# A change to a kernel

A Trainium2 kernel in Tile. Each change is traced through the code before it is run; then its result is given, and at the end why.

## The inputs

From the reference program:

~~~python
D_MODEL = 2048
BATCH = 1
SEQ = 256
DEPTH = 2
HEAD_DIM = 128
N_HEADS_BRANCH = 4
BRANCH_WIDTH = N_HEADS_BRANCH * HEAD_DIM
N_BRANCHES = 4
MIX_WIDTH = N_BRANCHES * BRANCH_WIDTH
MLA_Q_RANK = 384
MLA_KV_RANK = 256
MLA_NOPE = 128
MLA_ROPE = 64
MLA_V = 128
ROPE_THETA = 10000.0
DILATED_PATTERNS = ((128, 1), (512, 4), (2048, 16))
IDX_HEADS = 16
IDX_DIM = 64
TOPK_MAX = 256
DIFF_QK_DIM = HEAD_DIM // 2
REL_BUCKETS = 32
REL_MAX_DIST = 2048
N_BIAS_HEADS = 3 * N_HEADS_BRANCH
Q_BLOCK = 128
NORM_EPS = 1e-6
NEG_INF = -1e30
IN_SPLITS = (
    ("a_cq", MLA_Q_RANK), ("a_ckv", MLA_KV_RANK), ("a_krope", MLA_ROPE),
    ("b_q", BRANCH_WIDTH), ("b_k", BRANCH_WIDTH), ("b_v", BRANCH_WIDTH),
    ("c_q", BRANCH_WIDTH), ("c_k", BRANCH_WIDTH), ("c_v", BRANCH_WIDTH),
    ("c_qidx", IDX_HEADS * IDX_DIM), ("c_kidx", IDX_DIM), ("c_widx", IDX_HEADS),
    ("d_q", BRANCH_WIDTH), ("d_k", BRANCH_WIDTH), ("d_v", BRANCH_WIDTH),
    ("gate", MIX_WIDTH),
)
def setup_inputs(seed: int = 0) -> dict:
    key = jax.random.key(seed)
    ks = jax.random.split(key, 20)
    f32 = jnp.float32
    def nrm(k, shape, s):
        return jax.random.normal(k, shape, f32) * s
    def gain(k, shape):
        return 1.0 + 0.05 * jax.random.normal(k, shape, f32)
    return {
        "x": nrm(ks[0], (BATCH, SEQ, D_MODEL), 1.0),
        "c": nrm(ks[1], (BATCH, D_MODEL), 1.0),
        "w_ada": nrm(ks[2], (DEPTH, D_MODEL, 3 * D_MODEL), 0.5 * D_MODEL ** -0.5),
        "b_ada": nrm(ks[3], (DEPTH, 3 * D_MODEL), 0.02),
        "g_pre": gain(ks[4], (DEPTH, D_MODEL)),
        "g_post": gain(ks[5], (DEPTH, D_MODEL)),
        "w_in": nrm(ks[6], (DEPTH, D_MODEL, IN_WIDTH), D_MODEL ** -0.5),
        "g_q_a": gain(ks[7], (DEPTH, MLA_Q_RANK)),
        "w_uq_a": nrm(ks[8], (DEPTH, MLA_Q_RANK, N_HEADS_BRANCH * (MLA_NOPE + MLA_ROPE)), MLA_Q_RANK ** -0.5),
        "g_kv_a": gain(ks[9], (DEPTH, MLA_KV_RANK)),
        "w_ukv_a": nrm(ks[10], (DEPTH, MLA_KV_RANK, N_HEADS_BRANCH * (MLA_NOPE + MLA_V)), MLA_KV_RANK ** -0.5),
        "lam_q1": nrm(ks[11], (DEPTH, DIFF_QK_DIM), 0.1),
        "lam_k1": nrm(ks[12], (DEPTH, DIFF_QK_DIM), 0.1),
        "lam_q2": nrm(ks[13], (DEPTH, DIFF_QK_DIM), 0.1),
        "lam_k2": nrm(ks[14], (DEPTH, DIFF_QK_DIM), 0.1),
        "g_sub_d": gain(ks[15], (DEPTH, HEAD_DIM)),
        "w_out": nrm(ks[16], (DEPTH, MIX_WIDTH, D_MODEL), MIX_WIDTH ** -0.5),
        "rel_bias": nrm(ks[17], (REL_BUCKETS, N_BIAS_HEADS), 0.5),
    }
def setup_inputs(seed=0):
    import zlib
    import numpy as np
    out = dict(_drawn_inputs(seed))
    spreads = {}
    factors = {'g_q_a': 8.0,
     'g_kv_a': 6.258,
     'lam_q1': 3.455,
     'lam_k1': 3.439,
     'lam_q2': 4.1,
     'lam_k2': 4.663,
     'g_sub_d': 3.466}
    for name, (base, spread) in spreads.items():
        noise = np.random.default_rng([zlib.crc32(name.encode()), seed]).standard_normal(out[name].shape)
        drawn = base * np.exp(spread * noise) if base else spread * noise
        out[name] = __import__('jax').numpy.asarray(drawn.astype(out[name].dtype))
    for name, factor in factors.items():
        out[name] = (out[name] * factor).astype(out[name].dtype)
    return out
~~~

## The kernel

This version passes the check below.

~~~python
import math
from contextlib import ExitStack
import concourse.bass as bass
import concourse.tile as tile
from concourse import mybir
from concourse._compat import with_exitstack
F32 = mybir.dt.float32
F32R = mybir.dt.float32r
AF = mybir.ActivationFunctionType
ALU = mybir.AluOpType
AX = mybir.AxisListType
P = 128
D = 2048
S = 256
T = S // P
KT = D // P
KQ = 4
NL = 2
NH = 4
EPS = 1e-6
NEG = -1e30
MARK = -3e38
QR = 384
GW0 = QR + 16
GW1 = 384
(IDX0, IDX1, B_Q, B_K, B_V, C_Q, C_K, C_V, D_Q, D_K, D_V, GATE) = range(12)
LAT_Q, LAT_KV = -2, -1
C_ID, C_COS, C_SIN, C_MASK, C_HOT, C_ADD, C_END = (0, 128, 384, 640, 896, 1280, 1664)
PACE = {"open": 0, "phase1": 1.75, "phase": 1.7, "last": 1.25, "gate0": 0.5, "gate1": 1.75, "gate2": 1.75, "gate3": 1.75, "d": 1.0, "out": 1.0, "next": 1}
UNIT = {"b": 2, "early": 0, "a": 1, "c": 0, "d": 2}
PRIO = {"b": 0, "a": 50, "c": 50, "d": 0}
ORDER = ["X1ca2x03", "Xcax1203"]
LEAD = "bd"
EXTRA = 2
PACK = [0, 1]
PHASES = [[[0], [1], [2, 3], [4, 5], [6, 7]], [[0, 1, 2, 3], [4, 5, 6, 7]]]
UPTO = [[None, None, (0, 3), (0, 5), (0, 7)], [None, (1, 7)]]
HEAD = 4
K2 = KT // 2
NORM_ACT = 1
LATE = 6
OWN3 = 1
UNITS_OF = 12
SM_PAR, SM_LAM, SM_END = 16, 196, 708
N_PAR = 90
@with_exitstack
def trunk(ctx: ExitStack, tc: tile.TileContext, a):
    nc = tc.nc
    pool = lambda name, bufs=1, **kw: ctx.enter_context(tc.tile_pool(name=name, bufs=bufs, **kw))
    const = pool("const")
    big = pool("big")
    hp = pool("hp")
    lay = pool("lay")
    qkv = pool("qkv", 2)
    work = pool("work", 4)
    small = pool("small", 4)
    rawp = pool("rawp", 8)
    splp = pool("splp", 3)
    dram = pool("dram", 1, space=bass.MemoryType.DRAM)
    psm = pool("psm", 4, space=bass.MemoryType.PSUM)
    psa = pool("psa", 3, space=bass.MemoryType.PSUM)
    psd = pool("psd", 1, space=bass.MemoryType.PSUM)
    cst = const.tile([P, C_HOT], F32, name="cst")
    sml = const.tile([P, SM_LAM], F32, name="sml")
    nc.sync.dma_start(sml, a["small"][:, 0:SM_LAM])
    c_sb = sml[:, 0:KT]
    xt = [big.tile([P, 4, S], F32, name=f"big{q}") for q in range(KQ)]
    for q in range(KQ):
        nc.sync.dma_start(xt[q], a["xt"][:, 4 * q:4 * q + 4, :])
    nc.scalar.dma_start(cst[:, 0:P], a["cst"][:, 0:P])
    ident = cst[:, C_ID:C_ID + P]
    mhalf = const.tile([P, 8], F32, name="mhalf")
    nc.vector.memset(mhalf, -0.5)
    ones = const.tile([P, P], F32, name="ones")
    nc.vector.memset(ones, 1.0)
    def rsqrt_mean(out, ssq, n, w):
        ms = small.tile([P, 8], F32, name="ms")
        nc.vector.tensor_scalar(ms[:, :w], ssq, 1.0 / n, EPS, op0=ALU.mult, op1=ALU.add)
        nc.gpsimd.tensor_tensor(out, ms[:, :w], mhalf[:, :w], op=ALU.pow)
    sc = const.tile([P, KT], F32, name="sc")
    crep = lay.tile([P, 12 * S], F32, name="strip")[:, 0:32 * KT].rearrange("p (k r) -> p k r", r=32)
    nc.scalar.activation(sc, c_sb, AF.Tanh, scale=0.5)
    nc.vector.scalar_tensor_tensor(sc, sc, 1.0, c_sb, op0=ALU.add, op1=ALU.mult)
    nc.vector.tensor_scalar(sc, sc, 0.5, None, op0=ALU.mult)
    nc.vector.tensor_copy(crep, sc.unsqueeze(2).to_broadcast([P, KT, 32]))
    scb = const.tile([P, D], F32, name="scb")
    def make_row():
        row = a["c_row"]
        nc.gpsimd.dma_start(scb, bass.AP(tensor=row.tensor, offset=row.offset, ap=[[0, P], [1, D]]))
        for q in range(4):
            v = scb[:, 512 * q:512 * (q + 1)]
            th = work.tile([P, 512], F32, name="wk")
            nc.scalar.activation(th, v, AF.Tanh, scale=0.5)
            nc.vector.scalar_tensor_tensor(v, th, 1.0, v, op0=ALU.add, op1=ALU.mult)
    class Ada:
        def __init__(self):
            self.todo, self.loaded = [], []
            self.ps = self.part = None
            self.due = 0.0
            self.pace = self.unit = 0
            self.behind = None
        def load(self):
            li, u, n = self.todo.pop(0)
            w = rawp.tile([P, 1024], F32, name="raw")
            nc.sync.dma_start(w, a["w_ada"][UNITS_OF * li + u - 2, n])
            self.loaded.append((li, u, n, w))
        def sum(self):
            while self.loaded:
                li, u, n, w = self.loaded.pop(0)
                if n == 0:
                    self.part = small.tile([P, 8], F32, name="part")
                with tc.issue_after(self.behind):
                    nc.vector.scalar_tensor_tensor(w, w, 0.5, scb[:, 1024 * (n % 2):1024 * (n % 2 + 1)],
                                                   op0=ALU.mult, op1=ALU.mult, accum_out=self.part[:, n:n + 1])
                if n == 7:
                    self.finish(layers[li], li, u)
        def columns(self, lhs, w, last, n):
            for q in range(4):
                nc.tensor.matmul(self.ps[32 * q:32 * q + 32, 0:n], lhs, w[:, n * q:n * (q + 1)],
                                 start=not self.started, stop=last, tile_position=(0, 32 * q))
            self.started = True
        def opening(self, L, k2):
            for c in range(K2):
                yield
                if c == 0:
                    self.ps, self.started = psd.tile([P, 512], F32, name="ada_ps"), False
                w = rawp.tile([P, 1024], F32, name="raw")
                nc.sync.dma_start(w, a["w_ada0"][k2, c])
                for j in range(2):
                    self.columns(crep[:, 2 * c + j, :], w[:, 512 * j:512 * (j + 1)], 2 * c + j == KT - 1, 128)
            sb = work.tile([P, 512], F32, name="wk")
            nc.vector.transpose(sb[:, 0:128], self.ps[:, 0:128])
            v = sb[:, 0:128].rearrange("p (k r) -> p k r", r=32)[:, :, 0]
            self.modulation(L, k2, v[:, 0:2], v[:, 2:4])
            yield
        def modulation(self, L, k2, shift, scale):
            if k2 == 0:
                L.shift = lay.tile([P, KT], F32, name="shift", bufs=2)
                L.gain = lay.tile([P, KT], F32, name="gain", bufs=2)
            ks = slice(2 * k2, 2 * k2 + 2)
            nc.vector.tensor_add(L.shift[:, ks], shift, L.par[:, 2 * k2:2 * k2 + 2])
            g = L.gain[:, ks]
            nc.vector.scalar_tensor_tensor(g, scale, 1.0, L.par[:, 16 + 2 * k2:18 + 2 * k2],
                                           op0=ALU.add, op1=ALU.add)
            nc.vector.tensor_mul(g, g, L.par[:, 32 + 2 * k2:34 + 2 * k2])
        def finish(self, L, li, u):
            v = small.tile([P, 4], F32, name="parts")
            nc.vector.tensor_add(v, self.part[:, 0:8:2], self.part[:, 1:8:2])
            if u < K2:
                self.modulation(L, u, v[:, 0:2], v[:, 2:4])
            else:
                h, j = (u - K2) // 2, (u - K2) % 2
                if j == 0:
                    self.gate = small.tile([P, 8], F32, name="gcol", bufs=2)
                gc = self.gate[:, 4 * j:4 * j + 4]
                c0 = 54 + 4 * (u - K2)
                nc.vector.tensor_add(gc, v, L.par[:, c0:c0 + 4])
                nc.vector.tensor_mul(gc, gc, L.par[:, c0 + 16:c0 + 20])
                if j == 1:
                    L.row[h] = row = dram.tile([8, P], F32, name=f"row{li}{h}")
                    nc.gpsimd.dma_start(bass.AP(tensor=row.tensor, offset=row.offset, ap=[[1, P], [P, 8]]), self.gate)
        def stage(self, name, unit):
            self.pace, self.unit = PACE[name], unit
        def add(self, li, u):
            self.todo += [(li, u, n) for n in range(8)]
        def run(self, pace):
            self.sum()
            self.due += pace
            while self.due >= 1 and self.todo and self.todo[0][:2] <= self.limit:
                self.due -= 1
                self.load()
        def until(self, li, u):
            self.sum()
            while self.todo and self.todo[0][:2] <= (li, u):
                self.load()
                if len(self.loaded) == 2:
                    self.sum()
            self.sum()
            self.due = 0.0
    ada = Ada()
    class Layer:
        def __init__(self):
            self.row = [None, None]
            self.xt = None
            self.mix = [None] * 4
        def mixed(self, g):
            if self.mix[g] is None:
                lead = "abcd".index(self.lead)
                self.mix[g] = big.tile([P, 4, S], F32, name=f"big{3 if g == lead else lead if g == 3 else g}")
            return self.mix[g]
        def cols(self, t, c, w):
            return self.x[t][c // 1024][:, c % 1024:c % 1024 + w]
    layers = [Layer() for _ in range(NL)]
    def load_small(li):
        L = layers[li]
        lam = work.tile([P, 4, 64], F32, name="wk")
        nc.gpsimd.dma_start(lam, a["small"][:, SM_LAM + 256 * li:SM_LAM + 256 * (li + 1)])
        pr = lam[:, 0::2, :]
        nc.vector.tensor_mul(pr, pr, lam[:, 1::2, :])
        sm = small.tile([P, 2], F32, name="lamsm")
        nc.vector.tensor_reduce(sm, pr, axis=AX.X, op=ALU.add)
        nc.scalar.activation(sm, sm, AF.Exp)
        L.lam = lay.tile([P, 1], F32, name="lamv", bufs=2)
        lam_init = 0.8 - 0.6 * math.exp(-0.3 * li)
        nc.vector.scalar_tensor_tensor(L.lam, sm[:, 1:2], lam_init, sm[:, 0:1],
                                       op0=ALU.subtract, op1=ALU.subtract)
        L.gsub = lay.tile([P, 2], F32, name="gsub", bufs=2)
        for j in range(2):
            nc.vector.tensor_scalar(L.gsub[:, j:j + 1], L.par[:, 53:54], (1.0 - lam_init) / (1 + j), None, op0=ALU.mult)
    strip = None
    def make_strip():
        nonlocal strip
        strip = lay.tile([P, 12, S], F32, name="strip")
        hot = work.tile([P, 512], F32, name="wk")[0:32, 0:384]
        nc.gpsimd.dma_start(hot, a["cst"][0:32, C_HOT:C_ADD])
        addm = work.tile([P, 512], F32, name="wk")[0:12, 0:384]
        nc.gpsimd.dma_start(addm, a["cst"][0:12, C_ADD:C_END])
        rb = small.tile([32, 12], F32, name="rb", bufs=1)
        nc.gpsimd.dma_start(rb, a["rel_bias"])
        lp = psa.tile([P, 512], F32, name="att")[0:12, 0:384]
        nc.tensor.matmul(lp, rb, hot, start=True, stop=True)
        line = work.tile([P, 512], F32, name="wk")[0:12, 0:384]
        nc.vector.tensor_add(line, lp, addm)
        ld = dram.tile([12, 384], F32, name="line")
        nc.gpsimd.dma_start(ld, line)
        nc.gpsimd.dma_start(strip, bass.AP(tensor=ld.tensor, offset=ld.offset + 1, ap=[[1, P], [384, 12], [1, S]]))
    def strip_of(h0, nh, t):
        return strip[:, h0:h0 + nh, 0:P * (t + 1)][:, :, ::-1]
    def bank():
        return psm.tile([P, 512], F32, name="main")
    def split(src, w, to=None):
        hi, lo = to or (splp.tile([P, 1024], F32R, name=n)[:, :w] for n in ("whi", "wlo"))
        nc.scalar.copy(hi, src)
        ada.behind = nc.vector.tensor_sub(lo, src, hi).ins
        return hi, lo
    def weights(src, w, k2s, own=()):
        left = len(k2s)
        for k2 in k2s:
            raw = rawp.tile([P, 1024], F32, name="raw")[:, :2 * w]
            nc.sync.dma_start(raw, src[k2 // 2][:, 2 * w * (k2 % 2):2 * w * (k2 % 2 + 1)])
            hi, lo = (v.rearrange("p (a b) -> p a b", a=2) for v in split(raw, 2 * w, own[-left] if left <= len(own) else None))
            left -= 1
            for i in range(2):
                yield 2 * k2 + i, hi, lo, i
            if k2 % 2 or len(k2s) == 1:
                ada.run(ada.pace)
    def mm3(out, sh, sl, mh, ml, first, last):
        kw = dict(skip_group_check=True)
        nc.tensor.matmul(out, sh, mh, start=first, stop=False, **kw)
        nc.tensor.matmul(out, sh, ml, start=False, stop=False, **kw)
        nc.tensor.matmul(out, sl, mh, start=False, stop=last, **kw)
    class Act:
        def __init__(self):
            self.h = [hp.tile([P, 4, S], F32R, name=f"act_hi{q}") for q in range(KQ)]
            self.l = [hp.tile([P, 4, S], F32R, name=f"act_lo{q}") for q in range(KQ)]
        def at(self, kt, ts=slice(0, S)):
            return self.h[kt // 4][:, kt % 4, ts], self.l[kt // 4][:, kt % 4, ts]
    def tok_major(act, src, w, k2s, extra=0, ps=None, span=None, late=0, own=()):
        if ps is None:
            ps = [bank(), bank()]
        k0, k1 = span or (2 * k2s[0], 2 * k2s[-1] + 1)
        def tokens(t, kt, wh, wl, i):
            ah, al = act.at(kt, slice(t * P, (t + 1) * P))
            mm3(ps[t][:, 0:w], ah, al, wh[:, i, 0:w], wl[:, i, 0:w], kt == k0, kt == k1)
        held = []
        for n, (kt, wh, wl, i) in enumerate(weights(src, w + extra, k2s, own)):
            if n >= KT - late:
                held.append((kt, wh, wl, i))
                tokens(0, *held[-1])
                continue
            for t in range(T):
                tokens(t, kt, wh, wl, i)
            if extra:
                mm3(ps[0][0:extra, 256:512], wh[:, i, w:w + extra], wl[:, i, w:w + extra],
                    *act.at(kt), False, kt == k1)
        for x in held:
            tokens(1, *x)
        return ps
    def feat_major(act, src, k2s):
        ps = [bank(), bank()]
        k0, k1 = 2 * k2s[0], 2 * k2s[-1] + 1
        for kt, wh, wl, i in weights(src, 512, k2s):
            for m in range(4):
                ms = slice(m * P, (m + 1) * P)
                mm3(ps[m // 2][:, m % 2 * S:(m % 2 + 1) * S], wh[:, i, ms], wl[:, i, ms], *act.at(kt), kt == k0 and m % 2 == 0, kt == k1)
        return ps
    def latent(L, g, k2s, **kw):
        if g == LAT_Q:
            return tok_major(L.act, a["w_g0"][L.li], GW0, k2s, **kw)
        return tok_major(L.act, a["w_g1"][L.li], 256, k2s, GW1 - 256, **kw)
    def project(L, g, k2s, old=None):
        if g in (LAT_Q, LAT_KV):
            ps = latent(L, g, k2s)
        elif g in (B_V, C_V, D_V):
            ps = tok_major(L.act, a["w_g"][L.li, g], 512, k2s)
        else:
            ps = feat_major(L.act, a["w_g"][L.li, g], k2s)
        put(L, g, ps, k2s[0] > 0, old)
    def put(L, g, ps, add, old=None):
        dst = L.dest[g]
        for t, w in enumerate({LAT_Q: (GW0, GW0), LAT_KV: (512, 256)}.get(g, (512, 512))):
            d = dst[t] if g == LAT_KV else dst[:, t, :]
            if add:
                nc.vector.tensor_add(d, d if old is None else old[:, t, :], ps[t][:, :w])
            else:
                nc.scalar.copy(d, ps[t][:, :w])
    def norm_row(L, t):
        ssp = small.tile([P, 4], F32, name="ssp")
        jk = bank()
        for h in range(4):
            nc.scalar.activation(jk, L.cols(t, 512 * h, 512), AF.Square, accum_out=ssp[:, h:h + 1])
        ss = small.tile([P, 1], F32, name="ss")
        nc.vector.tensor_reduce(ss, ssp, axis=AX.X, op=ALU.add)
        rms_row(L, t, ss)
    def norm_rows_of_turned(L):
        acc = work.tile([P, 2, S], F32, name="on", bufs=1)
        for k2 in range(K2):
            sq = work.tile([P, 2, S], F32, name="wk") if k2 else acc
            nc.scalar.activation(sq, L.xt[k2 // 2][:, 2 * (k2 % 2):2 * (k2 % 2) + 2, :], AF.Square)
            if k2:
                nc.vector.tensor_add(acc, acc, sq)
        rs = []
        for t in range(T):
            rs.append(bank()[:, 0:1])
            for j in range(2):
                nc.tensor.matmul(rs[t], acc[:, j, t * P:(t + 1) * P], ones[:, 0:1], start=j == 0, stop=j == 1)
        yield
        for t in range(T):
            rms_row(L, t, rs[t])
        yield
    def rms_row(L, t, ss):
        rstd = small.tile([P, 1], F32, name="rstd")
        rsqrt_mean(rstd, ss, D, 1)
        if t == 0:
            L.rrow = lay.tile([P, S], F32, name="rrow")
        dg = work.tile([P, 512], F32, name="wk")[:, 0:P]
        nc.vector.tensor_scalar(dg, ident, rstd, None, op0=ALU.mult)
        rp = bank()[:, 0:P]
        nc.tensor.matmul(rp, ones, dg, start=True, stop=True)
        nc.scalar.copy(L.rrow[:, t * P:(t + 1) * P], rp)
    def turned(L, k2):
        tp = psa.tile([P, 2, S], F32, name="att")
        for t in range(T):
            for j in range(2):
                kt = 2 * k2 + j
                nc.tensor.transpose(tp[:, j, t * P:(t + 1) * P], L.cols(t, kt * P, P), ident)
        return tp
    def modulated(L, k2):
        if L.xt is not None:
            tp = L.xt[k2 // 2][:, 2 * (k2 % 2):2 * (k2 % 2) + 2, :]
        else:
            tp = L.tp.pop(0) if L.tp else turned(L, k2)
        full = work.tile([P, 2, S], F32, name="wk")
        for j in range(2):
            kt = 2 * k2 + j
            f, shift = full[:, j, :], L.shift[:, kt:kt + 1]
            hi, lo = L.act.at(kt)
            nc.vector.scalar_tensor_tensor(f, tp[:, j, :], L.gain[:, kt:kt + 1], L.rrow,
                                           op0=ALU.mult, op1=ALU.mult)
            nc.scalar.activation(hi, f, AF.Identity, bias=shift)
            done = nc.vector.scalar_tensor_tensor(lo, f, shift, hi, op0=ALU.add, op1=ALU.subtract)
        ada.behind = done.ins
    UNITS = ((0, (0, 1, 2, 3)), (1, (0, 1)), (1, (2, 3)))
    def scaled(out, src, by):
        if NORM_ACT:
            nc.scalar.activation(out, src, AF.Copy, scale=by)
        else:
            nc.vector.tensor_scalar(out, src, by, None, op0=ALU.mult)
    def exps(lg, nh, sw):
        mx = small.tile([P, 4], F32, name="mx", bufs=8)
        sm = small.tile([P, 4], F32, name="sm", bufs=8)
        nc.vector.tensor_reduce(mx[:, :nh], lg, axis=AX.X, op=ALU.max)
        nc.vector.tensor_scalar(mx[:, :nh], mx[:, :nh], -1.0, None, op0=ALU.mult)
        for i in range(nh):
            nc.scalar.activation(lg[:, i, :], lg[:, i, :], AF.Exp, bias=mx[:, i:i + 1],
                                 accum_out=sm[:, i:i + 1])
        return sm
    def transposed(pr):
        tp = psa.tile([P, 512], F32, name="att")
        for b in range(4):
            nc.tensor.transpose(tp[:, b * P:(b + 1) * P], pr[:, b * P:(b + 1) * P], ident)
        pt = work.tile([P, 512], F32, name="pt", bufs=2)
        nc.scalar.copy(pt, tp)
        return pt
    def attention(L, qk, v, scale, bias, base, gated=False):
        units = []
        for (t, heads), lgt in zip(UNITS, L.spare):
            ada.run(ada.unit)
            nh, sw = len(heads), P * (t + 1)
            ps = psa.tile([P, 512], F32, name="att")
            lv = ps.rearrange("p (h s) -> p h s", h=nh)
            qk(lv, t, heads, sw)
            lg = lgt.rearrange("p (h s) -> p h s", h=nh)
            nc.vector.scalar_tensor_tensor(lg, lv, scale, bias(t, heads), op0=ALU.mult, op1=ALU.add)
            units.append((t, heads, nh, sw, lgt, lg))
        for t, heads, nh, sw, lgt, lg in units:
            sm = exps(lg, nh, sw)
            rc = small.tile([P, 4], F32, name="rc")
            nc.vector.reciprocal(rc[:, :nh], sm[:, :nh])
            for i in range(nh):
                scaled(lg[:, i, :], lg[:, i, :], rc[:, i:i + 1])
            pt = transposed(lgt)
            po = psa.tile([P, 512], F32, name="att")
            for i, h in enumerate(heads):
                for st in range(t + 1):
                    b = i * (t + 1) + st
                    nc.tensor.matmul(po[:, i * P:(i + 1) * P], v[:, st, h * P:(h + 1) * P],
                                     pt[:, b * P:(b + 1) * P], start=st == 0, stop=st == t)
            m = L.mixed(base)[:, heads[0]:heads[0] + nh, t * P:(t + 1) * P]
            ov = po[:, 0:nh * P].rearrange("p (h s) -> p h s", h=nh)
            if gated:
                nc.vector.scalar_tensor_tensor(m, ov, 0.5, m, op0=ALU.mult, op1=ALU.mult)
            else:
                nc.scalar.copy(m, ov)
    def strip_bias(h0):
        def bias(t, heads):
            return strip_of(h0 + heads[0], len(heads), t)
        return bias
    def plain_qk(q, k):
        def qk(lv, t, heads, sw):
            for i, h in enumerate(heads):
                nc.tensor.matmul(lv[:, i, :], q[:, h, t * P:(t + 1) * P], k[:, h, 0:sw], start=True, stop=True)
        return qk
    def swapped(dst, src, n):
        for b in range(0, n, 32):
            nc.scalar.copy(dst[b:b + 32], src[b ^ 32:(b ^ 32) + 32])
    def rope(dsts, plain, swap, n):
        tmp = work.tile([P, 512], F32, name="wk")
        nc.vector.tensor_mul(tmp[:n, 0:256], swap, cst[:n, C_SIN:C_SIN + S])
        nc.vector.tensor_mul(tmp[:n, 256:512], plain, cst[:n, C_COS:C_COS + S])
        for dst in dsts:
            nc.vector.tensor_add(dst, tmp[:n, 0:256], tmp[:n, 256:512])
    def latents(L):
        L.lat = (qkv.tile([P, 5, S], F32R, name="lat_hi", bufs=1), qkv.tile([P, 5, S], F32R, name="lat_lo", bufs=1))
        L.kidx = qkv.tile([P, S], F32, name="kidx", bufs=1)
        L.wid = qkv.tile([P, T, 16], F32, name="wid", bufs=1)
        L.kr = qkv.tile([P, 2, S], F32, name="kr", bufs=1)
        nc.gpsimd.memset(L.kr, 0.0)
        lq, lkv = L.dest[LAT_Q], L.dest[LAT_KV]
        nc.vector.tensor_scalar(L.wid, lq[:, :, QR:GW0], 1.0 / 32.0, None, op0=ALU.mult)
        for src, w, k0, g0 in (((lq[:, 0, :], lq[:, 1, :]), QR, 0, 48), (lkv, 256, 3, 51)):
            n = w // P
            ss = small.tile([P, 2], F32, name="ss")
            rstd = small.tile([P, 2], F32, name="rstd")
            for t in range(T):
                jk = work.tile([P, 512], F32, name="wk")
                nc.scalar.activation(jk[:, :w], src[t][:, 0:w], AF.Square, accum_out=ss[:, t:t + 1])
            rsqrt_mean(rstd, ss, w, 2)
            for t in range(T):
                xt = work.tile([P, 512], F32, name="wk")
                nc.vector.tensor_scalar(xt[:, :w], src[t][:, 0:w], rstd[:, t:t + 1], None, op0=ALU.mult)
                tp = psa.tile([P, 512], F32, name="att")
                for j in range(n):
                    nc.tensor.transpose(tp[:, j * P:(j + 1) * P], xt[:, j * P:(j + 1) * P], ident)
                for j in range(n):
                    hi, lo = (v[:, k0 + j, t * P:(t + 1) * P] for v in L.lat)
                    src_j, g = tp[:, j * P:(j + 1) * P], L.par[:, g0 + j:g0 + j + 1]
                    nc.scalar.activation(hi, src_j, AF.Copy, scale=g)
                    nc.vector.scalar_tensor_tensor(lo, src_j, g, hi, op0=ALU.mult, op1=ALU.subtract)
        e0 = lkv[0][:, 256:512]
        for r in range(2):
            nc.vector.tensor_copy(L.kidx[64 * r:64 * r + 64, :], e0[64:P, :])
        if PACK[L.li]:
            kk = big.tile([P, 2, 512], F32R, name="big2")
            L.kparts = kk[:, 0, 0:S], kk[:, 1, 0:S]
            nc.scalar.copy(L.kparts[0], L.kidx)
            nc.vector.tensor_sub(L.kparts[1], L.kidx, L.kparts[0])
        sw = work.tile([P, 512], F32, name="wk")[0:64, 0:256]
        swapped(sw, e0, 64)
        rope((L.kr[0:64, 0, :], L.kr[64:P, 1, :]), e0[0:64, :], sw, 64)
    def branch_a(L, gated):
        (lh, ll), kr = L.lat, L.kr
        qn = qkv.tile([P, 4, S], F32, name="q")
        kn = qkv.tile([P, 4, S], F32, name="k")
        va = qkv.tile([P, T, 512], F32, name="v")
        qr = qkv.tile([P, 2, S], F32, name="qr", bufs=1)
        def up(src, w, n):
            raw = rawp.tile([P, 1024], F32, name="raw")[:, :w]
            nc.sync.dma_start(raw, src)
            return [v.rearrange("p (k c) -> p k c", k=n) for v in split(raw, w)]
        def feat(out, wh, wl, c, k0, n, first):
            for kt in range(n):
                mm3(out, wh[:, kt, c:c + P], wl[:, kt, c:c + P], lh[:, k0 + kt, :], ll[:, k0 + kt, :],
                    first and kt == 0, kt == n - 1)
        wh, wl = up(a["w_uq"][L.li, 0], 768, 3)
        rp = bank().rearrange("p (j s) -> p j s", j=2)
        for j in range(2):
            feat(rp[:, j, :], wh, wl, j * P, 0, 3, j == 0)
        sw = work.tile([P, 2, S], F32, name="wk")
        swapped(sw, rp, P)
        for j in range(2):
            rope((qr[:, j, :],), rp[:, j, :], sw[:, j, :], P)
        for g in range(2):
            qp = bank().rearrange("p (j s) -> p j s", j=2)
            wh, wl = up(a["w_uq"][L.li, 1 + g], 768, 3)
            for i in range(2):
                feat(qp[:, i, :], wh, wl, i * P, 0, 3, i == 0)
            nc.scalar.copy(qn[:, 2 * g:2 * g + 2, :], qp)
        wh, wl = up(a["w_ukv"][L.li, 0], 1024, 2)
        for j in range(2):
            kp = bank().rearrange("p (j s) -> p j s", j=2)
            for i in range(2):
                feat(kp[:, i, :], wh, wl, (2 * j + i) * P, 3, 2, i == 0)
            nc.scalar.copy(kn[:, 2 * j:2 * j + 2, :], kp)
        wh, wl = up(a["w_ukv"][L.li, 1], 1024, 2)
        for t in range(T):
            vp = bank()
            ts = slice(t * P, (t + 1) * P)
            for kt in range(2):
                mm3(vp, lh[:, 3 + kt, ts], ll[:, 3 + kt, ts], wh[:, kt, :], wl[:, kt, :], kt == 0, kt == 1)
            nc.scalar.copy(va[:, t, :], vp)
        def qk(lv, t, heads, sw):
            for i, h in enumerate(heads):
                nc.tensor.matmul(lv[:, i, :], qn[:, h, t * P:(t + 1) * P], kn[:, h, 0:sw], start=True, stop=False)
                nc.tensor.matmul(lv[:, i, :], qr[:, h // 2, t * P:(t + 1) * P], kr[:, h % 2, 0:sw],
                                 start=False, stop=True)
        def bias(t, heads):
            return cst[:, C_MASK + P * (1 - t):C_MASK + S].unsqueeze(1).to_broadcast(
                [P, len(heads), P * (t + 1)])
        attention(L, qk, va, 192.0 ** -0.5, bias, 0, gated)
    def index_scores(L, g):
        qi = L.dest[IDX0 + g].rearrange("p t (a s) -> p (t a) s", a=2)
        sc, kidx, wid = L.sc, L.kidx, L.wid
        if g == 0:
            for t in range(T):
                nc.vector.tensor_copy(sc[t], cst[:, C_MASK + P * (1 - t):C_MASK + S])
        if PACK[L.li]:
            qp = big.tile([P, 2, 4, P], F32R, name="big3")
            for r in range(2):
                own, other = (slice(64 * v, 64 * v + 64) for v in (r, 1 - r))
                nc.scalar.copy(qp[own, r], qi[own, :, P:S])
                nc.vector.tensor_sub(qp[other, r], qi[own, :, P:S], qp[own, r])
        for t in range(T):
            ada.run(ada.unit)
            sw = P * (t + 1)
            for jp in range(2):
                for r in range(2):
                    rs = slice(64 * r, 64 * r + 64)
                    dp = psa.tile([P, 512], F32, name="att")
                    for u in range(2):
                        out = dp[:, u * sw:(u + 1) * sw]
                        if t == 0 or not PACK[L.li]:
                            nc.tensor.matmul(out, qi[rs, 2 * jp + u, t * P:(t + 1) * P], kidx[rs, 0:sw], start=True, stop=True)
                        else:
                            for part in range(2):
                                nc.tensor.matmul(out, qp[:, r, 2 * jp + u, :], L.kparts[part], start=part == 0, stop=part == 1)
                    rl = work.tile([P, 512], F32, name="wk")
                    nc.scalar.activation(rl[:, 0:2 * sw], dp[:, 0:2 * sw], AF.Relu)
                    for u in range(2):
                        h = g * 8 + (2 * jp + u) * 2 + r
                        nc.vector.scalar_tensor_tensor(sc[t], rl[:, u * sw:(u + 1) * sw],
                                                       wid[:, t, h:h + 1], sc[t],
                                                       op0=ALU.mult, op1=ALU.add)
    def index_select(L):
        for t in range(T):
            s = L.sc[t]
            for _ in range(S // 4 // 8):
                m8 = small.tile([P, 8], F32, name="m8")
                nc.vector.max(m8, s)
                nc.vector.match_replace(s, m8, s, MARK)
            nc.vector.tensor_scalar(s, s, -2e38, NEG, op0=ALU.is_gt, op1=ALU.mult)
            for h in range(NH):
                nc.gpsimd.tensor_add(L.cb[t][:, h, :], strip_of(4 + h, 1, t)[:, 0, :], s)
    def branch_d(L, gated):
        q, k, v = heads_of(L, (D_Q, D_K, D_V))
        units = []
        for n, (t, heads) in enumerate(UNITS):
            ada.run(ada.unit)
            nh, sw = len(heads), P * (t + 1)
            lps = [psa.tile([P, 512], F32, name="att").rearrange("p (h s) -> p h s", h=nh) for _ in range(2)]
            for i, h in enumerate(heads):
                for half in range(2):
                    rs = slice(64 * half, 64 * half + 64)
                    nc.tensor.matmul(lps[half][:, i, :], q[rs, h, t * P:(t + 1) * P], k[rs, h, 0:sw],
                                     start=True, stop=True)
            es = L.spare4[2 * n:2 * n + 2]
            lgs = [e.rearrange("p (h s) -> p h s", h=nh) for e in es]
            for half in range(2):
                nc.vector.scalar_tensor_tensor(lgs[half], lps[half], 0.125, strip_bias(8)(t, heads),
                                               op0=ALU.mult, op1=ALU.add)
            units.append((t, heads, nh, sw, es[0], lgs))
        for t in range(T):
            on = work.tile([P, 512], F32, name="on", bufs=1)
            ssq = small.tile([P, 4], F32, name="dss")
            rst = small.tile([P, 4], F32, name="drs")
            r1s = small.tile([P, 4], F32, name="dr1")
            for tt, heads, nh, sw, e, lgs in units:
                if tt != t:
                    continue
                sms = [exps(lg, nh, sw) for lg in lgs]
                hs = slice(heads[0], heads[0] + nh)
                nc.vector.reciprocal(r1s[:, hs], sms[0][:, :nh])
                r2 = small.tile([P, 4], F32, name="rc")
                nc.vector.reciprocal(r2[:, :nh], sms[1][:, :nh])
                cf = small.tile([P, 4], F32, name="cf")
                nc.vector.scalar_tensor_tensor(cf[:, :nh], r2[:, :nh], L.lam[:, 0:1], sms[0][:, :nh],
                                               op0=ALU.mult, op1=ALU.mult)
                for i in range(nh):
                    nc.vector.scalar_tensor_tensor(lgs[0][:, i, :], lgs[1][:, i, :], cf[:, i:i + 1],
                                                   lgs[0][:, i, :], op0=ALU.mult, op1=ALU.add)
                pt = transposed(e)
                po = psa.tile([P, 512], F32, name="att")
                for i, h in enumerate(heads):
                    for st in range(t + 1):
                        b = i * (t + 1) + st
                        nc.tensor.matmul(po[:, i * P:(i + 1) * P], pt[:, b * P:(b + 1) * P],
                                         v[:, st, h * P:(h + 1) * P], start=st == 0, stop=st == t)
                for i, h in enumerate(heads):
                    nc.scalar.activation(on[:, h * P:(h + 1) * P], po[:, i * P:(i + 1) * P], AF.Copy,
                                         scale=r1s[:, h:h + 1])
            jk = work.tile([P, 512], F32, name="wk")
            for h in range(NH):
                nc.scalar.activation(jk[:, h * P:(h + 1) * P], on[:, h * P:(h + 1) * P], AF.Square,
                                     accum_out=ssq[:, h:h + 1])
            rsqrt_mean(rst, ssq, P, 4)
            for h in range(NH):
                nc.vector.tensor_scalar(on[:, h * P:(h + 1) * P], on[:, h * P:(h + 1) * P], rst[:, h:h + 1],
                                        None, op0=ALU.mult)
            tp = psa.tile([P, 512], F32, name="att")
            for h in range(NH):
                nc.tensor.transpose(tp[:, h * P:(h + 1) * P], on[:, h * P:(h + 1) * P], ident)
            m = L.mixed(3)[:, :, t * P:(t + 1) * P]
            tv = tp.rearrange("p (h s) -> p h s", h=NH)
            if gated:
                nc.vector.scalar_tensor_tensor(m, tv, L.gsub[:, 1:2], m, op0=ALU.mult, op1=ALU.mult)
            else:
                nc.scalar.activation(m, tv, AF.Copy, scale=L.gsub[:, 0:1])
    QKV = {"b": (B_Q, B_K, B_V), "c": (C_Q, C_K, C_V), "d": (D_Q, D_K, D_V)}
    def buffers(L):
        acc = lay.tile([P, 2 * GW0 + 768], F32, name="lat_acc")
        idx = lay.tile([P, D], F32, name="idx")
        L.spare = [acc[:, 512 * j:512 * (j + 1)] for j in range(3)]
        L.spare4 = [idx[:, 512 * j:512 * (j + 1)] for j in range(4)] + L.spare[:2]
        idx = idx.rearrange("p (g t c) -> p g t c", g=2, t=2)
        L.dest = {LAT_Q: acc[:, 0:2 * GW0].rearrange("p (t c) -> p t c", t=2),
                  LAT_KV: (acc[:, 2 * GW0:2 * GW0 + 512], acc[:, 2 * GW0 + 512:]),
                  IDX0: idx[:, 0], IDX1: idx[:, 1]}
        cbuf = lay.tile([P, 1920], F32, name="cbuf")
        L.sc = [cbuf[:, 1536:1664], cbuf[:, 1664:1920]]
        L.cb = [cbuf[:, 0:512].rearrange("p (h s) -> p h s", h=NH),
                cbuf[:, 512:1536].rearrange("p (h s) -> p h s", h=NH)]
    def qkv_buffers(L, gs):
        for g, n in zip(gs, "qkv"):
            L.dest[g] = qkv.tile([P, 2, 512], F32, name=n)
    def heads_of(L, gs):
        q, k = (L.dest[g].rearrange("p t (a s) -> p (t a) s", a=2) for g in gs[:2])
        return q, k, L.dest[gs[2]]
    def after(L, g):
        if g == LAT_KV:
            latents(L)
        elif g == IDX0:
            index_scores(L, 0)
        elif g == IDX1:
            index_scores(L, 1)
            index_select(L)
        elif g == (B_V if L.lead == "b" else D_V):
            (branch_b if L.lead == "b" else branch_d)(L, False)
    def branch_b(L, gated):
        q, k, v = heads_of(L, (B_Q, B_K, B_V))
        attention(L, plain_qk(q, k), v, P ** -0.5, strip_bias(0), 1, gated)
    def branch_c(L, gated):
        q, k, v = heads_of(L, (C_Q, C_K, C_V))
        attention(L, plain_qk(q, k), v, P ** -0.5,
                  lambda t, heads: L.cb[t][:, heads[0]:heads[0] + len(heads), :], 2, gated)
    def gate(L, g, first=False):
        gp = feat_major(L.act, a["w_g"][L.li, GATE + g], range(K2))
        for b in range(2):
            th = work.tile([P, 2, S], F32, name="wk")
            gv = gp[b].rearrange("p (j s) -> p j s", j=2)
            m = L.mixed(g)[:, 2 * b:2 * b + 2, :]
            nc.scalar.activation(th, gv, AF.Tanh, scale=0.5)
            if first:
                nc.vector.scalar_tensor_tensor(m, th, 1.0, gv, op0=ALU.add, op1=ALU.mult)
            else:
                nc.vector.scalar_tensor_tensor(th, th, 1.0, gv, op0=ALU.add, op1=ALU.mult)
                nc.vector.scalar_tensor_tensor(m, th, 0.5, m, op0=ALU.mult, op1=ALU.mult)
    def layer(li):
        L = layers[li]
        L.li = li
        if li == 1:
            ada.until(1, 3)
        else:
            with tc.manual_schedule(engines={mybir.EngineType.PE}):
                units, norm = ada.opening(L, 0), norm_rows_of_turned(L)
                for steps, then in ((3, True), (3, True), (3, False)):
                    for _ in range(steps):
                        next(units)
                    if then:
                        next(norm)
        L.act = Act()
        buffers(L)
        L.lead, other = LEAD[li], "bd".replace(LEAD[li], "")
        first = (LAT_Q, LAT_KV, IDX0, IDX1) + QKV[L.lead] + QKV["c"]
        qkv_buffers(L, QKV[L.lead])
        qkv_buffers(L, QKV["c"])
        begun = {}
        for n, k2s in enumerate(PHASES[li]):
            end = n == len(PHASES[li]) - 1
            upto = None if end else UPTO[li][n + 1]
            if li == 0 and n < 2:
                ada.stage("phase" if n else "open", 0)
            else:
                ada.stage(("last", "next")[li] if end else ("phase", "phase1")[li], UNIT["early"] if end and li == 0 else 0)
            ada.limit = upto or (1, UNITS_OF)
            if li == 1 and n == 0:
                lat = [[bank(), bank()] for _ in range(2)]
                for kq in range(2):
                    half = [2 * kq, 2 * kq + 1]
                    for k2 in half:
                        modulated(L, k2)
                    for ps, g in zip(lat, first):
                        latent(L, g, half, ps=ps, span=(0, 7))
            else:
                lat = []
                for k2 in k2s:
                    modulated(L, k2)
            if li == 0 and n == 0:
                nc.sync.dma_start(cst[:, P:C_HOT], a["cst"][:, P:C_HOT])
            if li == 0 and n == 2:
                make_strip()
            if li == 0 and n == 0:
                units = ada.opening(L, 1)
                with tc.manual_schedule(engines={mybir.EngineType.PE}):
                    for g, steps in zip(first[:HEAD], (1, 2, 3, 3)):
                        project(L, g, k2s)
                        for _ in range(steps):
                            next(units)
                make_row()
                continue
            for i, g in enumerate(first):
                if lat:
                    put(L, g, lat.pop(0), False)
                else:
                    project(L, g, [0, 1] if li == 0 and n == 1 and i >= HEAD else k2s)
                if end:
                    after(L, g)
            if not end:
                for g in begun:
                    project(L, g, k2s)
                if li == 0 and n - 1 < EXTRA:
                    g = QKV[other][3 - n]
                    begun[g] = L.dest[g] = big.tile([P, 2, 512], F32, name=f"big{n - 1}")
                    project(L, g, range(k2s[-1] + 1))
                ada.until(*upto)
        seen = {"abcd".index(L.lead)}
        for e in ORDER[li]:
            if e == "X":
                if li == 0:
                    ada.stage("d", 0)
                qkv_buffers(L, QKV[other])
                for g in QKV[other]:
                    if g in begun:
                        project(L, g, PHASES[0][-1], begun[g])
                    else:
                        project(L, g, range(K2))
            elif e in "acx":
                e = other if e == "x" else e
                g = "abcd".index(e)
                if li == 0:
                    ada.unit = UNIT[e]
                gated = g in seen
                with tc.high_priority(PRIO[e] if gated else 0):
                    (branch_a, branch_b, branch_c, branch_d)[g](L, gated)
                seen.add(g)
                ada.unit = 0
            else:
                if li == 0:
                    ada.stage("gate" + e, 0)
                g = int(e)
                gate(L, g, g not in seen)
                seen.add(g)
        act = Act()
        for kt in range(0, KT, 2):
            hi, lo = (v[kt // 4][:, kt % 4:kt % 4 + 2, :] for v in (act.h, act.l))
            m = L.mixed(kt // 4)[:, kt % 4:kt % 4 + 2, :]
            nc.scalar.copy(hi, m)
            nc.vector.tensor_sub(lo, m, hi)
        ada.until(li, UNITS_OF - 1)
        gg = []
        for h in range(2):
            gg.append(qkv.tile([P, 1024], F32, name="qk"[h]))
            row = L.row[h]
            nc.gpsimd.dma_start(gg[h], bass.AP(tensor=row.tensor, offset=row.offset, ap=[[0, P], [1, 1024]]))
        if li == 0:
            ada.stage("out", 0)
        x = [[big.tile([P, 1024], F32, name=f"big{2 * t + h}") for h in range(2)] for t in range(T)]
        for t in range(T):
            for h in range(2):
                nc.sync.dma_start(x[t][h], (a["x"] if li == 0 else x_dram)[t * P:(t + 1) * P, 1024 * h:1024 * (h + 1)])
        last = li == NL - 1
        if not last:
            layers[li + 1].x = x
        ssy = small.tile([P, T, 4], F32, name="ssy", bufs=1)
        ygs = []
        for n in range(4):
            late, own = 0, ()
            if n == 3:
                late = LATE
                own = [[qkv.tile([P, 5, S], F32R, name=f"lat_{v}", bufs=1).rearrange("p k s -> p (k s)")[:, 0:1024]
                        for v in ("hi", "lo")]]
                sp = lay.tile([P, D], F32R, name="idx")
                own.append([sp[:, 0:1024], sp[:, 1024:2048]])
                if OWN3:
                    own.insert(0, [lay.tile([P, 2 * GW0 + 768], F32R, name="lat_acc")[:, 0:1024],
                                   lay.tile([P, 1920], F32R, name="cbuf")[:, 0:1024]])
            ps = tok_major(act, a["w_out"][li, n], 512, range(K2), late=late, own=own)
            yg = qkv.tile([P, T, 512], F32, name="vqkv"[n])
            ygs.append(yg)
            for t in range(T):
                jk = work.tile([P, 512], F32, name="wk")
                nc.scalar.activation(jk, ps[t], AF.Square, accum_out=ssy[:, t, n:n + 1])
                nc.vector.tensor_mul(yg[:, t, :], ps[t], gg[n // 2][:, 512 * (n % 2):512 * (n % 2) + 512])
                if n < 3:
                    continue
                ss = small.tile([P, 1], F32, name="ss")
                rstd = small.tile([P, 1], F32, name="rstd")
                nc.vector.tensor_reduce(ss, ssy[:, t, :], axis=AX.X, op=ALU.add)
                rsqrt_mean(rstd, ss, D, 1)
                for m in range(4):
                    cs = slice(512 * m, 512 * (m + 1))
                    xs = x[t][m // 2][:, 512 * (m % 2):512 * (m % 2) + 512]
                    nc.vector.scalar_tensor_tensor(xs, ygs[m][:, t, :], rstd, xs, op0=ALU.mult, op1=ALU.add)
                    if last:
                        nc.sync.dma_start(a["out"][t * P:(t + 1) * P, cs], xs)
                if not last:
                    if t == 1:
                        layers[li + 1].tp = [turned(layers[li + 1], k2) for k2 in range(3)]
                    norm_row(layers[li + 1], t)
                    for h in range(2):
                        nc.sync.dma_start(x_dram[t * P:(t + 1) * P, 1024 * h:1024 * (h + 1)], x[t][h])
    x_dram = dram.tile([S, D], F32, name="x_mid")
    for li in range(NL):
        layers[li].par = sml[:, SM_PAR + N_PAR * li:SM_PAR + N_PAR * (li + 1)]
        load_small(li)
    layers[0].xt = xt
    ada.pace = 0
    for u in range(2, K2):
        ada.add(0, u)
    for li in range(NL):
        if li == 0:
            for l, u in (*((0, u) for u in range(K2, UNITS_OF)), *((1, u) for u in range(UNITS_OF))):
                ada.add(l, u)
        layer(li)
def _constants():
    import numpy as np
    f = np.float32
    c = np.zeros((P, C_END), f)
    c[:, C_ID:C_ID + P] = np.eye(P, dtype=f)
    half = 32
    inv = (f(10000.0) ** (-np.arange(half, dtype=f) / f(half))).astype(f)
    ang = np.arange(S, dtype=f)[None, :] * inv[:, None]
    c[:, C_COS:C_COS + S] = np.tile(np.cos(ang), (4, 1))
    c[:, C_SIN:C_SIN + S] = np.tile(np.concatenate([-np.sin(ang), np.sin(ang)]), (2, 1))
    p, j = np.arange(P)[:, None], np.arange(S)[None, :]
    c[:, C_MASK:C_MASK + S] = np.where(p + P - j >= 0, 0.0, NEG)
    off = np.arange(384) - P
    n = np.maximum(off, 0)
    nf = np.maximum(n, 16).astype(f)
    large = 16 + (np.log(nf / f(16)) / f(math.log(2048 / 16)) * f(16)).astype(np.int32)
    bucket = np.where(n < 16, n, np.minimum(large, 31))
    c[bucket, C_HOT + np.arange(384)] = 1.0
    mult = (off <= 128).astype(int) + (off % 4 == 0) + (off % 16 == 0)
    with np.errstate(divide="ignore"):
        lnm = np.where(mult > 0, np.log(np.maximum(mult, 1)), NEG)
    c[0:4, C_ADD:C_END] = np.where(off >= 0, lnm, NEG)
    c[4:12, C_ADD:C_END] = np.where(off >= 0, 0.0, NEG)
    return c
def _layout(i):
    import numpy as np
    i = {k: np.asarray(v) for k, v in i.items()}
    w = i["w_in"]
    col = lambda lo, hi: w[:, :, lo:hi]
    pack = lambda m: np.ascontiguousarray(
        m.reshape(NL, KQ, 4, P, m.shape[2]).transpose(0, 1, 3, 2, 4)).reshape(NL, KQ, P, 4 * m.shape[2])
    kv = np.concatenate([col(384, 640), col(640, 704), col(4800, 4864)], axis=2)
    starts = [704, 1216, 1728, 2240, 2752, 3264, 4880, 5392, 5904] + [6416 + 512 * g for g in range(4)]
    groups = [col(3776, 4288), col(4288, 4800)] + [col(b, b + 512) for b in starts]
    r = {}
    r["w_g0"] = pack(np.concatenate([col(0, QR), col(4864, 4880)], axis=2))
    r["w_g1"] = pack(kv)
    r["w_g"] = np.ascontiguousarray(np.stack([pack(g) for g in groups], axis=1))
    r["w_out"] = np.ascontiguousarray(
        np.stack([pack(i["w_out"][:, :, 512 * n:512 * (n + 1)]) for n in range(4)], axis=1))
    wa = i["w_ada"].reshape(NL, 2, 1024, 3, KT, P)
    ss = wa[:, :, :, 0:2].reshape(NL, 2, 1024, 2, K2, 2, P).transpose(0, 4, 3, 5, 1, 6, 2).reshape(NL, K2, 8, P, 1024)
    gt = wa[:, :, :, 2].reshape(NL, 2, 1024, 4, 4, P).transpose(0, 3, 4, 1, 5, 2).reshape(NL, 4, 8, P, 1024)
    r["w_ada"] = np.ascontiguousarray(np.concatenate([ss, gt], axis=1).reshape(NL * UNITS_OF, 8, P, 1024)[2:])
    ss = i["w_ada"][0].reshape(D, 3, D)[:, 0:2, 0:512].reshape(K2, 2, P, 2, 2, 2, 4, 32)
    r["w_ada0"] = np.ascontiguousarray(ss.transpose(4, 0, 2, 1, 6, 3, 5, 7)).reshape(2, K2, P, 1024)
    cols = lambda v: v.reshape(NL, -1, P).transpose(0, 2, 1)
    b = i["b_ada"].reshape(NL, 3, D)
    par = [cols(b[:, 0]), cols(b[:, 1]), cols(i["g_pre"]), cols(i["g_q_a"]), cols(i["g_kv_a"]), cols(i["g_sub_d"])]
    par += [cols(b[:, 2]), cols(i["g_post"]), np.zeros((NL, P, 4), np.float32)]
    par = np.concatenate(par, axis=2)
    r["c_row"] = np.ascontiguousarray(i["c"].reshape(D))
    uq = i["w_uq_a"].reshape(NL, QR, NH, 192)
    uq = np.concatenate([uq[..., :128].reshape(NL, QR, 512), uq[..., 128:].reshape(NL, QR, 256)], axis=2)
    uq = uq.reshape(NL, 3, P, 3, 256)[:, :, :, [2, 0, 1]].transpose(0, 3, 2, 1, 4)
    r["w_uq"] = np.ascontiguousarray(uq).reshape(NL, 3, P, 768)
    ukv = i["w_ukv_a"].reshape(NL, 2, P, NH, 2, 128).transpose(0, 4, 2, 1, 3, 5)
    r["w_ukv"] = np.ascontiguousarray(ukv).reshape(NL, 2, P, 1024)
    lam = np.stack([i["lam_q1"], i["lam_k1"], i["lam_q2"], i["lam_k2"]], axis=1)
    lam = np.broadcast_to(lam[:, None], (NL, P, 4, 64)).reshape(NL, P, 256)
    r["small"] = np.ascontiguousarray(
        np.concatenate([i["c"].reshape(KT, P).T, par[0], par[1], lam[0], lam[1]], axis=1))
    r["x"] = np.ascontiguousarray(i["x"].reshape(S, D))
    r["xt"] = np.ascontiguousarray(r["x"].reshape(S, KT, P).transpose(2, 1, 0))
    r["rel_bias"] = np.ascontiguousarray(i["rel_bias"])
    r["cst"] = _constants()
    return r
def kernel(**inputs):
    import numpy as _np
    import concourse.bacc as _bacc
    import concourse.tile as _tile
    from concourse import mybir as _mybir
    from concourse.bass_utils import run_bass_kernel_spmd as _run
    nc = _bacc.Bacc("TRN2", target_bir_lowering=False, num_devices=1)
    arrays, aps = {}, {}
    for name, arr in _layout(inputs).items():
        arrays[f"in_{name}_dram"] = arr
        aps[name] = nc.dram_tensor(f"in_{name}_dram", arr.shape, _mybir.dt.from_np(arr.dtype),
                                   kind="ExternalInput").ap()
    aps["out"] = nc.dram_tensor("out_0_dram", (S, D), _mybir.dt.float32, kind="ExternalOutput").ap()
    with _tile.TileContext(nc, schedule_with_timeline_sim=True) as tc:
        trunk(tc, aps)
    r = _run(nc, [arrays], core_ids=[0])
    return r.results[0]["out_0_dram"].reshape(1, S, D)
~~~

## The check

Each version is built for the chip and then run in the instruction-level simulator with its race detector on. The run must end, and the outputs must be finite and agree with the reference within bounds. A version can fail by a data race, a semaphore race, a deadlock, NaN or inf, wrong values, a read of memory that it has not written, or a refusal by the build. The simulator fills memory that was never written with NaN and refuses most reads of bytes that still belong to an earlier tile. Tile gives a tile its slot at its first write; tiles of one tag take their slots in the order in which the code first writes them, while other ready work may be reordered; a deadlock over slots is found when the kernel is built.

## Change 1, to the kernel above

~~~diff
--- before.py
+++ after.py
@@ -151,14 +151,17 @@
             else:
                 h, j = (u - K2) // 2, (u - K2) % 2
                 if j == 0:
-                    self.gate = small.tile([P, 8], F32, name="gcol", bufs=2)
+                    self.gate = small.tile([P, 32], F32, name="gcol", bufs=2)
                 gc = self.gate[:, 4 * j:4 * j + 4]
                 c0 = 54 + 4 * (u - K2)
                 nc.vector.tensor_add(gc, v, L.par[:, c0:c0 + 4])
                 nc.vector.tensor_mul(gc, gc, L.par[:, c0 + 16:c0 + 20])
                 if j == 1:
-                    L.row[h] = row = dram.tile([8, P], F32, name=f"row{li}{h}")
-                    nc.gpsimd.dma_start(bass.AP(tensor=row.tensor, offset=row.offset, ap=[[1, P], [P, 8]]), self.gate)
+                    turn = small.tile([P, 32], F32, name="grow", bufs=2)
+                    nc.vector.transpose(turn, self.gate)
+                    L.row[h] = row = dram.tile([8, 4, 32], F32, name=f"row{li}{h}")
+                    for q in range(4):
+                        nc.gpsimd.dma_start(row[:, q, :], turn[32 * q:32 * q + 8, :])
         def stage(self, name, unit):
             self.pace, self.unit = PACE[name], unit
         def add(self, li, u):
~~~

### Trace

1. The hunk, line by line.
   - `gcol` in pool `small` widens from [P, 8] to [P, 32], 2 buffers.
   - New tag `grow`, [P, 32] F32, 2 buffers, written by a VectorE transpose of the whole `self.gate`.
   - The DRAM tile `row{li}{h}` changes from [8, P] to [8, 4, 32], still 1024 elements.
   - One GpSimd DMA becomes four, each from 8 partitions of `turn` starting at 32q.

2. Index map. The Trainium skill's VectorE page states that the engine's transpose works on separate 32×32 blocks. With 128 partitions and 32 columns there are four blocks, so turn[32q+i, j] = gate[32q+j, i].
   - The DMA for q takes i = 0..7 into row[i, q, j], flat address 128i + 32q + j.
   - The old pattern `[[1, P], [P, 8]]` put gate[p, i] at p + 128i. With p = 32q+j the two are equal.
   - Examples: q=0, i=0, j=0 gives 0; q=2, i=5, j=3 gives 640+64+3 = 707, which is p=67, i=5; q=3, i=7, j=31 gives 1023.
   - The reader `ap=[[0, P], [1, 1024]]` stays valid, so the values stored are the intended ones.

3. Are the operands legal? Source and destination are both F32 in SBUF, both of the transpose's dimensions are multiples of 32, and `opening` already transposes F32 to F32. The DMA slices start at partitions 0, 32, 64 and 96, step partitions only in dim 0, and have a contiguous last dimension of 128 bytes. Nothing illegal appears.

4. Space in bytes per partition, before the change:
   - const: 3584+784+32+512+64+8192 = 13168.
   - big: 16384. hp: 32768.
   - lay: 12288+128+128+8+16+1024+6272+8192+7680 = 35736.
   - qkv: 24576+10240+1024+128+2048+2048 = 40064.
   - work: 8192+2048+4096 = 14336.
   - small: 1328. rawp: 32768. splp: 24576.
   - Total 211128, against 208 KiB = 212992.

   Growth is 2×96 for `gcol` plus 2×128 for `grow`, 448 bytes, giving 211576. Rounding each small slot up to 32 bytes would add about 1128, giving 212704, which is still below. The space check closes, subject to the exact usable limit.

5. Ordering. The transpose reads `self.gate` after the `tensor_mul` that writes `gc`, on one engine but through tracked tiles, so Tile places the wait. Each DMA depends on `turn`, and the later broadcast load reads `row` after all four writes. The four DMAs write disjoint addresses. With two buffers in each tag, the third `gcol` and `grow` (layer 1, h=0) wait for the release of the first; nothing that release needs comes later in code order. No race or cycle appears.

6. Who writes each byte that the transpose reads? The only writers of `self.gate` are the two lines through `gc = self.gate[:, 4 * j:4 * j + 4]`.
   - u=8 gives j=0: columns 0..3. u=9 gives j=1: columns 4..7, and then the transpose runs.
   - u=10 and u=11 repeat this for h=1 in the second slot.
   - `nc.vector.transpose(turn, self.gate)` takes columns 0..31. Columns 8..31, 96 bytes on each of 128 partitions, have no writer. No memset of `gcol` exists.

7. Could the unwritten columns be harmless? For the output they are: they land in turn rows 32q+8..32q+31, which no DMA takes. The read itself still happens. `gcol` has its own slots in `small`, which stays open for the whole kernel, so on the first use (layer 0, u=9) those bytes are memory that nothing has written, filled with NaN. The check fails a version for such a read, even if the result is discarded.

8. Does an earlier transpose show the same partial cover? In `opening`, `self.ps[:, 0:128]` is written in full by the four matmuls with 32 partitions and 128 columns each. That operand is fully defined; the new one is not.

9. Later trips: layer 1 reuses the same two slots, and columns 8..31 are still unwritten, so the fault repeats at every j=1. The first meeting is certain on every schedule: the transpose for layer 0, h=0, when `finish` runs with u=9.

10. Weighing: addressing, legality, ordering and space close. The certain fault is the read of 24 unwritten columns by the transpose. The NaN copied into unused rows of `turn` is the same event seen one step later, and never reaches the output, so wrong values are not expected. The forecast is a refusal for reading memory never written, with a NaN report on the way as the lesser possibility.

Verdict before the run: it reads memory that it has not written, or goes out of bounds (chance of passing: 6 in 100).

### Result

The version read memory that it had not written, or went out of bounds.

~~~text
RuntimeError: Attempt to read data for sbuf tensor gcol_3306 (id: 477) accessed memory that's partially uninitialized
~~~

## Trying a fix

Steps 6 and 7 found this fault: the message's `gcol_3306` is `self.gate`, and "partially uninitialized" fits its columns 8 to 31. A repair must write those columns in every new `gcol` tile before the transpose; at j == 0, where the tile is made, one memset does it.

~~~diff
--- before.py
+++ after.py
@@ -153,4 +153,5 @@
                 if j == 0:
                     self.gate = small.tile([P, 32], F32, name="gcol", bufs=2)
+                    nc.vector.memset(self.gate[:, 8:32], 0.0)
                 gc = self.gate[:, 4 * j:4 * j + 4]
                 c0 = 54 + 4 * (u - K2)
~~~

The memset fills columns 8 to 31 and the two `gc` writes fill 0 to 7, so all 32 columns are defined, in all four `gcol` tiles. No bytes are added, and the build already accepted the space. The zeros land in rows of `turn` that no DMA takes. What the first fault may hide is the dependency between four sliced writes of `row` and its raw-pattern reader; `ld` already pairs a plain write with such a reader. Chance of passing: 91 in 100.

The patched version passed the check.

The patched version passes, so columns 8..31 were the one fault that the check met; the patched version was not run on a chip. The memset defines bytes whose transposed rows no DMA takes, so the stored values do not depend on it: it quiets the check. It keeps the whole change and adds one VectorE instruction per `gcol` tile. The other `nc.vector.transpose`, in `opening`, needs no such line.

## Why change 1 failed

The deciding rule is the check's own: a VectorE transpose may not read a byte before it is written, even if the result is dropped. Before the change the DMA read a `gcol` of [P, 8], and the two `gc` writes covered all of it. By the block rule of step 2 only the checker objects: a chip would move leftover bytes into rows that nobody reads (not run).

The trace in hindsight. Step 6 decided it, and step 7 rightly separated the harmless destination from the forbidden read.

The space of step 4 was recounted: 211128 bytes before the change, 448 of growth, 211576 after, and 212704 with the slots of every pool rounded up to multiples of 32 bytes, against 212992. Of the 1128 bytes that the rounding adds, 1008 are in `small`, 104 in `lay` and 16 in `const`.

Step 4 left the exact usable limit open; the build reached the simulator, and the patched version has the same tiles, so the space fits. The patched version also keeps the four DMAs and the row layout, which settles the addressing of step 2 and the ordering of step 5 for the simulator.

To carry over. For every instruction that reads a tile, check that each byte in its operand has a writer before it, including bytes whose results are never used. A tile widened so that a 32×32 block transpose can take it whole is one case: the columns that pad it need a writer too.
